# A change to a kernel

A Trainium2 kernel in Tile. Each change is traced through the code before it is run; then its result is given, and at the end why.

## The inputs

From the reference program:

~~~python
D_MODEL = 1024
BATCH = 1
SEQ = 256
DEPTH = 1
ATTN_HEADS = 8
ATTN_KV_HEADS = 2
ATTN_GROUP = ATTN_HEADS // ATTN_KV_HEADS
ATTN_HEAD_DIM = 64
ATTN_WIDTH = ATTN_HEADS * ATTN_HEAD_DIM
KV_WIDTH = ATTN_KV_HEADS * ATTN_HEAD_DIM
WINDOW = 128
ATTN_BLOCK = 128
HGRN_HEADS = 4
HGRN_DK = 128
HGRN_DV = 128
HGRN_WIDTH = HGRN_HEADS * HGRN_DK
HGRN_V_WIDTH = HGRN_HEADS * HGRN_DV
HGRN_CHUNK = 32
N_BRANCHES = 2
IN_WIDTH = ATTN_WIDTH + 2 * KV_WIDTH + 2 * HGRN_WIDTH + 2 * HGRN_V_WIDTH + N_BRANCHES * D_MODEL
PEER_HEADS = 8
PEER_N_KEYS = 128
PEER_N_EXPERTS = PEER_N_KEYS * PEER_N_KEYS
PEER_KEY_DIM = 128
PEER_TOPK = 16
PEER_TOKEN_BLOCK = 128
EPS = 1e-6
MASK_VALUE = -1e30
N_MEM = 256
D_MIX = D_MODEL
D_A = D_MIX // 4
D_B = D_MIX // 4
D_C = D_MIX // 2
H_A = 4
H_B = 4
H_C = 4
DH_A = D_A // H_A
DH_B = D_B // H_B
DH_C = D_C // H_C
CHUNK = 128
CONV_B = 31
CONV_C = 4
CONV_F = 3
N_XHEADS = 4
DH_X = D_MODEL // N_XHEADS
D_FF = ((8 * D_MODEL // 3 + 255) // 256) * 256
def setup_inputs(seed=0):
    out = dict(first_inputs(seed))
    for name, value in second_inputs(seed + 1).items():
        if name != "x":
            out[name + "_2"] = value
    return out
def setup_inputs(seed=0):
    import zlib
    import numpy as np
    out = dict(_drawn_inputs(seed))
    spreads = {}
    factors = {'hgrn_lb_logits': 3.351,
     'norm_mix_g_2': 2.989,
     'b_igate_2': 64.0,
     'ln_a_g_2': 8.0,
     'ln_a_b_2': 8.0,
     'conv_b_b_2': 4.061,
     'gn_b_g_2': 8.0,
     'gn_b_b_2': 8.0,
     'conv_c_b_2': 3.574,
     'hn_c_g_2': 7.824,
     'skip_c_2': 8.0,
     'norm_x_g_2': 8.0,
     'norm_mem_g_2': 8.0,
     'norm_ffn_g_2': 11.962,
     'conv_f_b_2': 17.227,
     'final_g_2': 7.844}
    for name, (base, spread) in spreads.items():
        noise = np.random.default_rng([zlib.crc32(name.encode()), seed]).standard_normal(out[name].shape)
        drawn = base * np.exp(spread * noise) if base else spread * noise
        out[name] = __import__('jax').numpy.asarray(drawn.astype(out[name].dtype))
    for name, factor in factors.items():
        out[name] = (out[name] * factor).astype(out[name].dtype)
    return out
~~~

## The kernel

This version passes the check below. Parts that the changes do not touch are left out, as marked.

~~~python
from contextlib import ExitStack
import numpy as np
import concourse.bass as bass
import concourse.tile as tile
from concourse import mybir
import concourse._compat as _compat
def _quiet(msg, *args, **kwargs):
    pass
_compat.warn_once_per_call_stack = _quiet
_compat.log.warn_once_per_call_stack = _quiet
try:
    bass.log.warn_once_per_call_stack = _quiet
except Exception:
    pass
F32 = mybir.dt.float32
# ... lines 16 to 19 left out
OP = mybir.AluOpType
AX = mybir.AxisListType
PSUM = bass.MemoryType.PSUM
T = 256
D = 1024
NC8 = 8
EPS = 1e-6
LN_EPS = 1e-5
DFF = 2816
NFF = DFF // 128
# ... lines 30 to 62 left out
for _i in range(1, NFF + 1):
    SEQ2 += ([f"ug{_i}", f"uv{_i}"] if _i < NFF else []) + ([f"dn{_i - 2}"] if _i > 1 else [])
SEQ2 += [f"dn{NFF - 1}"]
# ... lines 66 to 77 left out
for _n, _w in (("lag", 256), ("lab", 256), ("bs", 256), ("wq", 512), ("wk", 512), ("wv", 512), ("ws", 512),
               ("gw", 64), ("gb", 8), ("gx", 8), ("gm", 8), ("gf", 8), ("gz", 8),
# ... lines 80 to 87 left out
class Clock:
# ... lines 89 to 101 left out
    def new(self, ap):
        t = ap.tensor
        if ap.name not in self.floor:
            ring = self.ring.setdefault(t.tag, [])
            f = 0.0
            if len(ring) >= (t.tag_meta.bufs or 1):
                old = ring.pop(0)
                f = max([r[4] for r in self.writes.pop(old, [])] + [r[4] for r in self.reads.pop(old, [])] + [0.0])
# ... lines 110 to 136 left out
    def add(self, e, cost, out, ins, done=0.0):
# ... lines 138 to 164 left out
def halves(ap):
    if len(ap.shape) == 3:
        return ap.rearrange("p e (n k) -> p e k n", k=2)
    return ap.rearrange("p (n k) -> p k n", k=2)
def plain(ap):
    return ap.rearrange("p (k n) -> p k n", k=2)
def _agree(out, a, k):
# ... lines 172 to 176 left out
    def f(v):
# ... lines 178 to 181 left out
        return plain(v)
    return f(out), [f(v) for v in a], {n: f(v) for n, v in k.items()}
class Engine:
    def __init__(self, clock, key, real):
        self._clock, self._key, self._real = clock, key, real
    def __getattr__(self, name):
        f = getattr(self._real, name)
        def call(out, *a, **k):
# ... lines 190 to 196 left out
            else:
                cost = self._cost(name, _free(out), a, k)
                self._clock.add(self._key, cost, out, ins)
                acc = k.get("accum_out")
                if acc is not None:
                    self._clock.add(self._key, 0.0, acc, [])
            return r
        return call
    def _cost(self, name, n, a, k):
# ... lines 206 to 209 left out
        aps = sum(isinstance(v, bass.AP) for v in list(a[1:]) + [k.get("scale")])
# ... lines 211 to 217 left out
        if self._key == "S":
            aps = sum(isinstance(k.get(v), bass.AP) for v in ("scale", "bias"))
# ... lines 220 to 228 left out
class Slots:
    def __init__(self, Q, V, S, pool, seq, srcs):
        self.Q, self.V, self.S, self.pool, self.seq, self.srcs = Q, V, S, pool, seq, srcs
# ... lines 232 to 235 left out
            t = self.pool.tile([128, 1024], F32, name="wraw", bufs=RAW_BUFS)
# ... lines 237 to 248 left out
    def pre_l(self, k):
        while self.nl <= min(k, len(self.seq) - 1):
# ... lines 251 to 253 left out
            t = self.pool.tile([128, 1024], F32R, name="wl", bufs=3)
            n = self.nl
            self.V.tensor_tensor(t, self.raw.pop(n), self.hi[n].bitcast(F32), op=OP.subtract)
            self.lo[n] = t
            self.nl += 1
            self.dma(n + RAW_BUFS)
    def take(self, name):
        n = self.i
        assert self.seq[n] == name, (self.seq[n], name)
        self.i += 1
        if name in PLAIN:
            return self.raw[n]
        return self.hi.pop(n), self.lo.pop(n)
# ... lines 267 to 273 stand in the diff
                                                       ("PE", nc.tensor), ("Q", nc.sync))]
    es = ExitStack()
    es.enter_context(tc.manual_schedule())
    con = es.enter_context(tc.tile_pool(name="con", bufs=1))
    wp = es.enter_context(tc.tile_pool(name="wp", bufs=3))
    ps = es.enter_context(tc.tile_pool(name="ps", bufs=2, space=PSUM))
    def pool(name, side=None):
        e = ExitStack()
        kw = {"side": side} if side else {}
        return e, e.enter_context(tc.tile_pool(name=name, bufs=1, reuse_waits="tile", **kw))
    srcs = {("1", n): w1[i] for n, i in W1.items()}
    srcs.update({("2", n): w2[i] for n, i in W2.items()})
    srcs.update({("u", j): uT[j] for j in range(NKEY)})
    srcs.update({("v", j): vT[j] for j in range(NKEY)})
# ... lines 288 to 291 left out
    nc.scalar.dma_start(sm, smalls)
    for c in range(0, 8, 2):
        Q.dma_start(x[:, c:c + 2], xT[:, c:c + 2])
# ... lines 295 to 297 left out
    def cs(name, i=None):
        o, w = SM[name] if name in SM else S2[name]
        t = sm if name in SM else later_["s2t"]
        return t[:, o:o + w] if i is None else t[:, o + i:o + i + 1]
# ... lines 302 to 310 left out
    V.memset(ones_d, 1.0 / D)
    ident = con.tile([128, 128], F32, name="ident")
    G.iota(ident, pattern=[[1, 128]], base=0, channel_multiplier=-1, allow_small_or_imprecise_dtypes=True)
    V.tensor_scalar(ident, ident, 0.0, None, op0=OP.is_equal)
    warm = ps.tile([128, 128], F32, name="aux")
    for _ in range(WARM):
        nc.tensor.matmul(warm, ident, ident, start=True, stop=True)
# ... lines 318 to 390 left out
        return ps.tile([128, T], F32, name="mm")
# ... lines 392 to 395 left out
    def slot(name, mm, evac):
        i = W.i
        bank_v = paired[0] and vs.n > 0
        paired[0] = bank_v
        if bank_v:
            vs.take(1)
        w = W.take(name)
        p = mm(w)
        paired[0] = False
        W.done(i)
        W.pre_l(i + 2)
        step()
        clock.at(0.0)
        if evac is not None:
            evac(p)
        if bank_v:
            vs.put(1)
    def form2(a, tag="mm", order=halves):
# ... lines 414 to 429 left out
    def form2h(a):
        def mm(w):
# ... lines 432 to 436 left out
            return halves(p)
        return mm
    def form1(a, pv, i, e, width):
        ah, al = a
        def mm(w):
            wh, wl = w
            for t in range(2):
                ts = slice(t * 128, (t + 1) * 128)
                for cc in range(e):
# ... lines 446 to 450 left out
                    PE.matmul(o, ah[:, c, ts], h, start=first, stop=False, skip_group_check=True)
                    PE.matmul(o, al[:, c, ts], h, start=False, stop=False, skip_group_check=True)
                    PE.matmul(o, ah[:, c, ts], l, start=False, stop=last, skip_group_check=True)
                if t == 0:
                    half()
            return [halves(p) for p in pv]
        return mm
    def pair(names, a, evacs, then=None, block=1, order=range(8), key=None, tokens=halves):
# ... lines 459 to 500 left out
    def acc_new():
        return [ps.tile([128, 2, T], F32, name="v", bufs=4) for _ in range(4)]
    def formv(acc, a, first, last):
        ah, al = map(in_turn, a)
        def mm(w):
            wh, wl = w
            for n in range(8):
                s = slice(n * 128, (n + 1) * 128)
                o = by_two(acc[n // 2][:, n % 2])
                PE.matmul(o, wh[:, s], ah, start=first and n % 2 == 0, stop=False, skip_group_check=True)
                PE.matmul(o, wl[:, s], ah, start=False, stop=False, skip_group_check=True)
                PE.matmul(o, wh[:, s], al, start=False, stop=last and n % 2 == 1, skip_group_check=True)
                if n == 3:
                    half()
        return mm
    def formr(acc, a, first, last):
        ah, al = a
        def mm(w):
            wh, wl = w
            for t in range(2):
                ts = slice(t * 128, (t + 1) * 128)
                for h in range(2):
                    hs = slice(h * 512, (h + 1) * 512)
                    o = by_two(flat2(acc[2 * t + h]))
                    PE.matmul(o, ah[:, ts], in_turn(wh[:, hs]), start=first, stop=False, skip_group_check=True)
                    PE.matmul(o, ah[:, ts], in_turn(wl[:, hs]), start=False, stop=False, skip_group_check=True)
                    PE.matmul(o, al[:, ts], in_turn(wh[:, hs]), start=False, stop=last, skip_group_check=True)
                if t == 0:
                    half()
        return mm
    def flat2(p):
        return p.rearrange("p e t -> p (e t)")
    def split(hd, ld, src, scale=None):
        if scale is None:
            S.copy(hd, src)
            V.tensor_tensor(ld, src, hd.bitcast(F32), op=OP.subtract)
        else:
            S.activation(hd, src, AF.Copy, scale=scale)
            V.scalar_tensor_tensor(ld, src, scale, hd.bitcast(F32), op0=OP.mult, op1=OP.subtract)
    def stat_psum():
        return ps.tile([128, T], F32, name="aux")
    def stat_mm(pc, sqs, first=True, last=True):
        for k, q in enumerate(sqs):
            for t in range(2):
                PE.matmul(pc[:, t:t + 1], q[:, t * 128:(t + 1) * 128], ones_d,
                          start=first and k == 0 and t == 0, stop=last and k == len(sqs) - 1, skip_group_check=True)
    def stat_cols():
        return ps.tile([128, 8], F32, name="aux")
    def rsqrt_cols(dst, src, e, scale=1.0, E=None):
        vv = con.tile([128, 4], F32, name="rsv", bufs=2)[:, 0:_free(dst)]
        V.tensor_scalar(vv, src, scale, e, op0=OP.mult, op1=OP.add)
        rsqrt_of(dst, vv, E or V)
# ... lines 553 to 577 left out
    def rows_of(dst, cols, n=2):
        p = ps.tile([128, n, 128], F32, name="aux")
        for k in range(n):
            PE.transpose(p[:, k], cols[:, k:k + 1].to_broadcast([128, 128]), ident)
        S.copy(dst.rearrange("p (k t) -> p k t", t=128), p)
    def raw(c, src, g, turned=False):
        h, l = hh[0][:, c], hh[1][:, c]
        if turned:
            h, l, src = plain(h), plain(l), halves(src)
        S.activation(h, src, AF.Copy, scale=g[:, c:c + 1])
        V.scalar_tensor_tensor(l, src, g[:, c:c + 1], h.bitcast(F32), op0=OP.mult, op1=OP.subtract)
    class Norm:
        def __init__(self, turned=False):
            self.turned = turned
            self.rst = None
# ... lines 593 to 596 left out
        def settled(self):
            while self.rst is None or self.open:
                yield
        def chain(self, sqs, e=EPS):
            yield from xs.get(1)
            pst = stat_cols()
            stat_mm(pst, sqs())
            flags.add(("stat", id(self)))
            yield
            sd = con.tile([128, 2], F32, name="sd", bufs=2)
            rsqrt_cols(sd, pst[:, 0:2], e)
            yield
            xs.put(1)
            yield from self.rows(sd)
        def rows(self, sd):
            yield from xs.get(1)
            p = ps.tile([128, 2, 128], F32, name="aux")
            for k in range(2):
                PE.transpose(p[:, k], sd[:, k:k + 1].to_broadcast([128, 128]), ident)
            yield
            rst = con.tile([128, T], F32, name="rst")
            S.copy(rst.rearrange("p (k t) -> p k t", t=128), p)
            xs.put(1)
            self.rst = rst
            for f, late in self.wait:
                go(f(rst), late)
        def when(self, f, late=1):
            if self.rst is None:
                self.wait.append((f, late))
            else:
                go(f(self.rst), late)
        def to(self, dst, *fs, late=1):
            def ev(p):
                if self.rst is None and not self.normal:
                    S.copy(dst, p)
                    def scale(rst):
                        tt(dst, dst, rst, OP.mult)
# ... lines 634 to 638 left out
                    self.wait.append((scale, min(late, 1)))
# ... lines 640 to 642 left out
                else:
                    V.tensor_tensor(dst, p, self.rst, op=OP.mult)
# ... lines 645 to 647 left out
        def renorm(self, src, g, np_):
            while self.rst is None:
                yield
            ts = []
            for c in range(8):
                t = np_().tile([128, T], F32, name="nt", bufs=8)
                V.scalar_tensor_tensor(t, src[:, c], g[:, c:c + 1], self.rst, op0=OP.mult, op1=OP.mult)
# ... lines 655 to 658 left out
        def renorm_to(self, src, g, pool, dst, flag):
            while self.rst is None:
                yield
            for c in range(8):
                t = pool.tile([128, T], F32, name="nt", bufs=3)
                V.scalar_tensor_tensor(t, src[:, c], g[:, c:c + 1], self.rst, op0=OP.mult, op1=OP.mult)
# ... lines 665 to 668 left out
        def write(self, must=False):
# ... lines 670 to 673 left out
            for c, t in enumerate(self.ts):
                h, l = hh[0][:, c], hh[1][:, c]
                if self.turned:
                    h, l, t = plain(h), plain(l), halves(t)
# ... lines 678 to 680 left out
    class Sums:
        def __init__(self, np_):
            self.np_ = np_
            self.sum = np_.tile([128, T], F32, name="ssum")
            self.n = 0
        def sq(self, src, **kw):
            t = self.np_.tile([128, T], F32, name="sq1", bufs=2)
            S.activation(t, src, AF.Square, **kw)
            return t
        def add(self, src):
            if self.n == 0:
                S.activation(self.sum, src, AF.Square)
            else:
                G.tensor_tensor(self.sum, self.sum, self.sq(src), op=OP.add)
            self.n += 1
        def finish(self, src):
            t = self.sq(src)
            p = stat_cols()
            stat_mm(p, [self.sum, t])
            return p
    def residual(n, sums, g, scale=None, key=None, turned=False):
        def ev(p):
            if key is not None:
                need((key, n))
            if scale is None:
                V.tensor_tensor(x[:, n], x[:, n], p, op=OP.add)
            else:
                V.scalar_tensor_tensor(x[:, n], p, scale, x[:, n], op0=OP.mult, op1=OP.add)
            if n < 7:
                def later():
                    raw(n, x[:, n], g, turned)
                    sums.add(x[:, n])
                    yield
                go(later())
            else:
                raw(n, x[:, n], g, turned)
                sums.last = sums.sq(x[:, n])
# ... lines 718 to 724 stand in the diff
    n1_ = Norm()
    sq = bp.tile([128, 8, T], F32, name="sq", tag="t8b")
    for c in range(8):
        raw(c, x[:, c], cs("g1"))
        if c in (1, 3):
            W.pre_h(c // 2)
            W.pre_l(c // 2)
        if c % 2:
            G.tensor_tensor(sq[:, c - 1:c + 1], x[:, c - 1:c + 1], x[:, c - 1:c + 1], op=OP.mult)
    W.pre_h(2)
    for c in range(2, 8, 2):
        V.tensor_tensor(sq[:, 0:2], sq[:, 0:2], sq[:, c:c + 2], op=OP.add)
    bias = bp.tile([128, 8, T], F32, name="bias", tag="t8a")
    dist = bp.tile([128, T], F32, name="dist")
    G.iota(dist, pattern=[[-1, T]], base=128, channel_multiplier=1, allow_small_or_imprecise_dtypes=True)
    for h in range(8):
        G.tensor_scalar(bias[:, h], dist, -(2.0 ** (-(h + 1))), 0.0, op0=OP.mult, op1=OP.add)
    G.affine_select(bias, bias, pattern=[[0, 8], [-1, T]], compare_op=OP.is_ge, fill=-1e30, base=128,
                    channel_multiplier=1)
    G.affine_select(bias, bias, pattern=[[0, 8], [1, T]], compare_op=OP.is_gt, fill=-1e30, base=0,
                    channel_multiplier=-1)
# ... lines 746 to 750 left out
    G.affine_select(cm, cm, pattern=[[1, 128]], compare_op=OP.is_ge, fill=0.0, base=0, channel_multiplier=-1)
    cm3 = cm.rearrange("p (c i) -> p c i", i=32)
    G.affine_select(cm3, cm3, pattern=[[-32, 4], [0, 32]], compare_op=OP.is_ge, fill=0.0, base=0,
                    channel_multiplier=1)
# ... lines 755 to 760 left out
    def g_lb():
# ... lines 762 to 764 left out
        V.tensor_tensor(mx, cs("lb0"), cs("lb1"), op=OP.max)
        V.tensor_tensor(e0, cs("lb0"), mx, op=OP.subtract)
        V.tensor_tensor(e1, cs("lb1"), mx, op=OP.subtract)
# ... lines 768 to 771 left out
        V.tensor_tensor(e1, e0, e1, op=OP.add)
        V.reciprocal(e1, e1)
        V.tensor_tensor(lb, e0, e1, op=OP.mult)
# ... lines 775 to 782 left out
    def g_vt():
        yield from xs.get(1)
        pv = ps.tile([128, 2, 128], F32, name="aux")
        for b in range(2):
            PE.transpose(pv[:, b], vTt[:, b * 128:(b + 1) * 128], ident)
# ... lines 788 to 791 left out
    def g_attn(b):
# ... lines 793 to 817 left out
        V.tensor_reduce(mx, sc, axis=AX.X, op=OP.max)
        V.tensor_tensor(mx, mx, cs("sink"), op=OP.max)
        V.tensor_scalar(nm, mx, -1.0, None, op0=OP.mult)
        V.tensor_tensor(sk, cs("sink"), mx, op=OP.subtract)
        yield
        S.activation(sk, sk, AF.Exp)
        for h in range(4):
            S.activation(sc[:, h], sc[:, h], AF.Exp, bias=nm[:, h:h + 1], accum_out=sm_[:, h:h + 1])
        if b:
            yield
        for h in range(4, 8):
            S.activation(sc[:, h], sc[:, h], AF.Exp, bias=nm[:, h:h + 1], accum_out=sm_[:, h:h + 1])
        yield
        V.tensor_tensor(sm_, sm_, sk, op=OP.add)
        V.reciprocal(sm_, sm_)
        for h0 in range(0, 8, 4):
            V.tensor_tensor(sc[:, h0:h0 + 4], sc[:, h0:h0 + 4],
                            sm_[:, h0:h0 + 4, None].to_broadcast([128, 4, nk]), op=OP.mult)
# ... lines 836 to 841 left out
        for s, kb in items:
            yield from xs.get(1)
            pt = ps.tile([128, 4, 128], F32, name="aux")
            for i in range(4):
                PE.transpose(pt[:, i], sc[:, s * 4 + i, kb * 128:(kb + 1) * 128], ident)
# ... lines 847 to 875 left out
    def g_hgrn():
        yield from n1_.settled()
        S.activation(hf, hf, AF.Sigmoid)
        S.activation(eb, hq, AF.Tanh, scale=0.5)
# ... lines 880 to 885 left out
        V.scalar_tensor_tensor(hq, eb, 1.0, hq, op0=OP.add, op1=OP.mult)
# ... lines 887 to 890 left out
        V.tensor_tensor(ch(kd), ch(hb)[:, :, 31:32].to_broadcast([128, 32, 32]), ch(hb), op=OP.subtract)
        S.activation(ki, hb, AF.Exp, scale=-1.0)
        yield
        S.activation(kd, kd, AF.Exp)
        V.tensor_tensor(hq, hq, eb, op=OP.mult)
        V.tensor_tensor(ki, ki, hk, op=OP.mult)
        V.tensor_copy(dec.rearrange("p h c -> p (h c)"), ch(eb)[:, :, 31])
        yield
        V.tensor_tensor(hk, hk, kd, op=OP.mult)
# ... lines 900 to 904 left out
    def g_hpair(g):
# ... lines 906 to 915 left out
        for e, h in enumerate(hs):
            for t in range(2):
                PE.transpose(pk[:, 2 * e + t], hk[:, h, t * 128:(t + 1) * 128], ident)
# ... lines 919 to 939 left out
        def states(c0, c1):
            for c in range(c0, c1):
                t, r = divmod(c, 4)
# ... lines 943 to 953 left out
        for e, h in enumerate(hs):
            for t in range(2):
                PE.matmul(po[:, e, t * 128:(t + 1) * 128], hv[:, t, h * 128:(h + 1) * 128], aT[:, h, t],
                          start=e == 0 and t == 0, stop=False, skip_group_check=True)
# ... lines 958 to 961 left out
        for e, h in enumerate(hs):
            for c in range(1, 8):
                PE.matmul(po[:, e, c * 32:(c + 1) * 32], st[e, c - 1], hq[:, h, c * 32:(c + 1) * 32], start=False,
                          stop=e == 1 and c == 7, skip_group_check=True)
# ... lines 966 to 969 left out
        S.activation(s2, po, AF.Square)
# ... lines 971 to 973 left out
        pm = stat_cols()
# ... lines 975 to 979 left out
        sd = bp.tile([128, 4], F32, name="sdh", bufs=2)
        rsqrt_cols(sd, pm[:, 0:4], 16 * EPS, 4.0)
# ... lines 982 to 985 left out
        for i in range(4):
            PE.transpose(p[:, i], sd[:, i:i + 1].to_broadcast([128, 128]), ident)
        yield
        s2 = p.rearrange("p (e t) i -> p e (t i)", e=2)
        V.scalar_tensor_tensor(o, o, cs("hgn"), s2, op0=OP.mult, op1=OP.mult)
# ... lines 991 to 996 left out
    def g_hg():
        for g in range(2):
            S.activation(hb[:, 2 * g:2 * g + 2], hg[:, 2 * g:2 * g + 2], AF.Tanh, scale=0.5)
        yield
        V.scalar_tensor_tensor(hg, hb, 1.0, hg, op0=OP.add, op1=OP.mult)
# ... lines 1002 to 1016 left out
    go(n1_.chain(lambda: [sq[:, 0], sq[:, 1]]))
    go(n1_.renorm(x, cs("g1"), lambda: bp))
    pair([n1("ak"), n1("av")], h1, [n1_.to(kT), n1_.to(vTt, g_vt)], block=4)
    go(g_lb())
    def slot1(n, evac, f=None):
        n1_.write()
        slot(n1(n), f or form2(h1), evac)
# ... lines 1024 to 1031 left out
    for j in range(4):
        slot(n1(f"hq{j}"), form2(h1), copy_to(hq[:, j]))
    take_v()
    pvv = [ps.tile([128, 512], F32, name="v", bufs=4) for _ in range(2)]
    for i in range(4):
        if i == 1:
            go(g_hgrn())
        def ev(p):
            for t in range(2):
                S.copy(plain(hv[:, t]), p[t])
            flags.add("hv")
            vs.put(2)
        slot(n1(f"hi{i}"), form1(h1, pvv, i, 2, 512), ev if i == 3 else None)
    for j in range(4):
        slot(n1(f"hg{j}"), form2(h1), copy_to(hg[:, j]))
    go(g_hg())
    def tanh_to(dst):
        return lambda p: S.activation(dst, p, AF.Tanh, scale=0.5)
    for n in range(8):
        slot(n1(f"ga{n}"), form2(h1), tanh_to(ga[:, n]))
    for i in range(4):
        gs = ga[:, 2 * i:2 * i + 2]
        need(("attn", 0), ("attn", 1))
        slot(n1(f"pa{i}"), form2h((yH, yL)), lambda p, gs=gs: [V.scalar_tensor_tensor(
# ... lines 1056 to 1081 left out
    for n in GP:
        i = int(n[2])
        if n[0] == "g":
            slot(n1(n), form2(h1), tanh_to(gh[:, i]))
        else:
            need(("hgrn", 0), ("hgrn", 1))
            slot(n1(n), form2h((hH, hL)), merge(i))
    sums = Sums(bp)
    pair([n1("wo0"), n1("wo1")], (mH, mL), [residual(n, sums, cs("g2"), 0.5, turned=True) for n in range(2)], key="m1")
    for n in range(2, 8):
        slot(n1(f"wo{n}"), form2((mH, mL)), residual(n, sums, cs("g2"), 0.5, turned=True))
    drain()
    if stop == "x1":
        b1.close()
        return finish_out()
# ... lines 1097 to 1099 left out
    go(n2_.chain(lambda: [sums.sum, sums.last]))
    go(n2_.renorm(x, cs("g2"), lambda: peer["tk"][1]))
# ... lines 1102 to 1118 left out
    G.iota(iota, pattern=[[1, 128]], base=0, channel_multiplier=0, allow_small_or_imprecise_dtypes=True)
# ... lines 1120 to 1172 left out
    for kind, n in PQ_ORDER[2:]:
# ... lines 1174 to 1228 left out
        V.tensor_scalar(a, ps_, 4, None, op0=OP.logical_shift_right)
        V.tensor_scalar(b, ps_, 15, None, op0=OP.bitwise_and)
        V.tensor_scalar(p0, ps_, 2, None, op0=OP.logical_shift_right)
        V.tensor_scalar(p1, ps_, 3, None, op0=OP.bitwise_and)
        V.tensor_scalar(fm, ps_, 64.0, None, op0=OP.is_ge)
# ... lines 1234 to 1238 left out
        V.tensor_tensor(f1, f1, af[1], op=OP.subtract)
        V.tensor_tensor(f0, f0, fm, op=OP.mult)
        V.tensor_tensor(f1, f1, fm, op=OP.mult)
        V.tensor_tensor(af[0], af[0], f0, op=OP.add)
        V.tensor_tensor(af[1], af[1], f1, op=OP.add)
# ... lines 1244 to 1344 left out
    acc = acc_new()
# ... lines 1346 to 1366 left out
    n2x, np2 = pool("n2", "right")
    kvx, kv = pool("kv", "right")
# ... lines 1369 to 1394 left out
    G.affine_select(sel, sel, pattern=[[1, 4], [0, 128]], compare_op=OP.is_equal, fill=0.0, base=0,
                    channel_multiplier=-1)
# ... lines 1397 to 1400 left out
    def g_mem():
# ... lines 1402 to 1411 left out
        sd = np2.tile([128, 2], F32, name="sd", bufs=2)
# ... lines 1413 to 1416 left out
        rst = np2.tile([128, T], F32, name="std")
# ... lines 1418 to 1435 left out
    G.affine_select(wsT, wsT, pattern=[[0, 4], [1, 128]], compare_op=OP.is_ge, fill=0.0, base=0, channel_multiplier=-1)
# ... lines 1437 to 1444 left out
    n2 = lambda n: ("2", n)
# ... lines 1446 to 1483 left out
        slot(n, fmp if n in PLAIN else fm, copy_to(mk[:, i]))
# ... lines 1485 to 1487 left out
    sq = mp.tile([128, 8, T], F32, name="sq", tag="yH")
# ... lines 1489 to 1507 left out
        r1 = np2.tile([128, T], F32, name="std")
# ... lines 1509 to 1520 left out
    def gates():
# ... lines 1522 to 1525 left out
        for t in range(2):
            ts = slice(t * 128, (t + 1) * 128)
            for c in range(8):
                PE.matmul(p[:, t], h3[0][:, c, ts], gw[:, c], start=t == 0 and c == 0, stop=False, skip_group_check=True)
                PE.matmul(p[:, t, 0:8], h3[1][:, c, ts], gw[:, c, 0:8], start=False, stop=t == 1 and c == 7,
                          skip_group_check=True)
        go(g_gt(p), P_GT)
    def g_gt(p):
        z = mp.tile([128, 2, 8], F32, name="gz")
# ... lines 1535 to 1545 left out
        S.activation(ya, ya, AF.Exp, scale=-1.0)
# ... lines 1547 to 1550 left out
        V.scalar_tensor_tensor(zf, zf, 0.0, yu, op0=OP.min, op1=OP.subtract)
# ... lines 1552 to 1581 left out
        S.activation(emt, col[:, :, 1], AF.Exp, scale=-1.0)
# ... lines 1583 to 1601 left out
    def g_xc(h):
# ... lines 1603 to 1605 left out
        ccw = cs("ccw")[:, 4 * h:4 * h + 4]
        S.activation(xa, xc, AF.Identity, scale=ccw[:, 3:4], bias=cs("ccb", h))
# ... lines 1608 to 1611 left out
        S.activation(sg, xa, AF.Tanh, scale=0.5)
        yield "V"
        V.scalar_tensor_tensor(xa, sg, 1.0, xa, op0=OP.add, op1=OP.mult)
# ... lines 1615 to 1624 left out
        G.tensor_scalar(sk[h], xa, cs("skp", h), 0.5, op0=OP.mult, op1=OP.mult)
        yield "S"
        S.activation(qT[h], p[:, 0], AF.Copy, scale=0.5 * 128.0 ** -0.5)
        S.activation(kT[h], p[:, 1], AF.Copy, scale=0.5)
        S.activation(kx[:, h], p2[:, 2], AF.Copy, scale=0.5)
# ... lines 1630 to 1633 left out
    def ev_tanh(dst, key, scale=0.5):
        def g():
            S.activation(dst, dst, AF.Tanh, scale=0.5)
# ... lines 1637 to 1647 left out
    V.tensor_scalar(cbw2, cs("cbw"), 0.5, None, op0=OP.mult)
    yp = [mp.tile([128, T], F32, name=f"yp{i}") for i in range(2)]
    def g_confp(i):
        w = cbw2[:, 31 * i:31 * i + 31]
        G.memset(yp[i], 0.0)
        for s in range(31 - NPOOL, 31):
            t = mp.tile([128, T], F32, name="pt", bufs=4)
            S.activation(t[:, s:], yb[i][:, :T - s], AF.Copy, scale=w[:, 30 - s:31 - s])
# ... lines 1656 to 1659 left out
    def g_conf(i):
        w = cbw2[:, 31 * i:31 * i + 31]
        y = mp.tile([128, T], F32, name="yc", bufs=2)
        S.activation(y, yb[i], AF.Identity, scale=w[:, 30:31], bias=cs("cbb", i))
# ... lines 1664 to 1669 left out
        V.tensor_tensor(y, y, yp[i], op=OP.add)
# ... lines 1671 to 1673 left out
        PE.matmul(p, ones_v, y, start=True, stop=True)
        yield
        V.tensor_tensor(y, y, p, op=OP.subtract)
        xs.put(1)
        sq = mp.tile([128, T], F32, name="sqb", bufs=2)
        S.activation(sq, y, AF.Square)
        yield ("PE",)
        yield from xs.get(1)
        pv = stat_cols()
        for t in range(2):
            PE.matmul(pv[:, 2 * t:2 * t + 2], sq[:, t * 128:(t + 1) * 128], grp, start=True, stop=True)
        yield "G"
        sd = mp.tile([128, 4], F32, name="sdc", bufs=2)
        rsqrt_cols(sd, pv[:, 0:4], LN_EPS, E=G)
# ... lines 1688 to 1690 left out
        V.tensor_copy(wide, sd[:, :, None].to_broadcast([128, 4, 64]))
# ... lines 1692 to 1694 left out
        for t in range(2):
            PE.transpose(p[:, t], wide[:, 2 * t:2 * t + 2].rearrange("p g i -> p (g i)"), ident)
# ... lines 1697 to 1699 left out
        V.tensor_scalar(y, y, cs("gng", i), cs("gnb", i), op0=OP.mult, op1=OP.add)
        yield "S"
        S.activation(sq, y, AF.Tanh, scale=0.5)
        yield "V"
        V.scalar_tensor_tensor(y, sq, 1.0, y, op0=OP.add, op1=OP.mult)
# ... lines 1705 to 1711 left out
    def g_gmlp():
# ... lines 1713 to 1717 left out
        for t in range(2):
            S.activation(tj, gv[:, t], AF.Square, bias=m[:, t:t + 1], accum_out=va_[:, t:t + 1])
        yield "G"
        rsqrt_cols(va_, va_, LN_EPS, 1.0 / T, G)
# ... lines 1722 to 1724 left out
        G.tensor_tensor(gv, gv, c2("lag")[:, None, :].to_broadcast([128, 2, T]), op=OP.mult)
        G.tensor_tensor(gv, gv, c2("lab")[:, None, :].to_broadcast([128, 2, T]), op=OP.add)
        yield ("PE",)
        yield ("PE",)
        for a in range(2):
# ... lines 1730 to 1739 left out
            V.tensor_tensor(sa, pa, bsv[:, None, :].to_broadcast([128, 2, 128]), op=OP.add)
# ... lines 1741 to 1748 left out
    def g_cell(h):
# ... lines 1750 to 1763 left out
        for c in range(2):
            S.activation(E[:, c], pm[:, c * 128:(c + 1) * 128], AF.Exp, scale=-1.0, bias=col[:, c, 0, h:h + 1])
        S.activation(qw, pm[:, 128:T], AF.Exp, scale=-1.0, bias=mc)
        xs.put(1)
        G.affine_select(E, E, pattern=[[0, 2], [1, 128]], compare_op=OP.is_ge, fill=0.0, base=0,
                        channel_multiplier=-1)
# ... lines 1770 to 1773 left out
        V.tensor_tensor(E, E, pS, op=OP.mult)
# ... lines 1775 to 1793 left out
        for c in range(2):
            S.activation(hc[:, c, h], pn[:, c, 0:128], AF.Copy, scale=den[:, c:c + 1], accum_out=mu[:, c, h:h + 1])
# ... lines 1796 to 1799 left out
        for c in range(2):
            S.activation(tj, hc[:, c, h], AF.Square, bias=mu[:, c, h:h + 1], accum_out=va[:, h, c:c + 1])
        yield "G"
        rsqrt_cols(va[:, h], va[:, h], LN_EPS, 1.0 / 128, G)
# ... lines 1804 to 1809 left out
        for c in range(2):
            PE.transpose(p[:, c], hc[:, c, h], ident)
        yield "V"
        V.scalar_tensor_tensor(sk[h], p.rearrange("p c t -> p (c t)"), cs("hng", h), sk[h], op0=OP.mult, op1=OP.add)
# ... lines 1814 to 1821 left out
    def ev_av(p):
        for t in range(2):
            S.activation(gv[:, t], p[t], AF.Gelu, scale=c2_[:, t:t + 1], accum_out=gm[:, t:t + 1])
# ... lines 1825 to 1836 left out
    def mv_slot(i):
        n, e = divmod(i, 2)
        if e == 0:
            mvp[n] = bank()
            if not mvt:
                mvt.append(kv.tile([128, 2, D], F32, name="mv", tag="xm"))
# ... lines 1843 to 1847 left out
        slot(n2(f"mv{i}"), form1(hm, mvp[n], e, 4, T), ev if e else None)
    pair([n2("xc0"), n2("xc1")], h3, [ev_xc(0), ev_xc(1)])
    gates()
    for h in range(2, 4):
        slot(n2(f"xc{h}"), f3, ev_xc(h))
# ... lines 1853 to 1855 left out
    for k, n in enumerate(MIX + FILL):
        kind, i = n[:2], int(n[2])
# ... lines 1858 to 1860 left out
        if kind == "bg":
            slot(n2(n), f3, ev_tanh(yb[i], ("bg", i)))
        elif kind == "ba":
            slot(n2(n), f3, ev_ba(i))
        elif kind == "av":
            if i == 0:
                while n3_.rst is None:
                    step(True)
                pvv = bank()
            slot(n2(n), form1(h3, pvv, i, 4, T), ev_av if i else None)
        elif kind == "oc":
            slot(n2(n), f3, ev_tanh(so[:, i], ("oc", i)))
        elif kind == "au":
            slot(n2(n), f3, ev_au(i))
        elif kind == "mk":
# ... lines 1876 to 1880 left out
    sums = Sums(np2)
    pair([n2("wo0"), n2("wo1")], (mix["yH"], yL), [residual(n, sums, cs("gx"), key="x3") for n in range(2)],
         order=(0, 1, 4, 5, 6, 7, 2, 3), key="m2")
    for n in range(2, 8):
        slot(n2(f"wo{n}"), form2((mix["yH"], yL)), residual(n, sums, cs("gx"), key="x3"))
    drain()
    def closing(*pools):
        for p in pools:
            p.close()
    if stop == "x4":
        closing(mpx, kvx, n2x)
        return finish_out()
    n4_ = Norm()
    go(n4_.chain(lambda: [sums.sum, sums.last]))
# ... lines 1895 to 1901 left out
    def ev_xq(n):
        h, e = divmod(n, 2)
        return n4_.to(xq[h][:, e], *([lambda: g_xattn(h, xq[h])] if e else []))
    def g_xattn(h, q):
# ... lines 1906 to 1914 left out
        V.tensor_reduce(mx, p, axis=AX.X, op=OP.max)
        V.tensor_scalar(mx, mx, -1.0 / 16, None, op0=OP.mult)
        for t in range(2):
            S.activation(pr[:, t], p[:, t], AF.Exp, scale=1.0 / 16, bias=mx[:, t:t + 1], accum_out=sm_[:, t:t + 1])
# ... lines 1919 to 1926 left out
        for t in range(2):
            for m in range(2):
                PE.transpose(pt[:, m, t * 128:(t + 1) * 128], pr[:, t, m * 128:(m + 1) * 128], ident)
# ... lines 1930 to 1948 left out
    pair([n2("xq0"), n2("xq1")], h4, [ev_xq(0), ev_xq(1)])
    for n in range(2, 8):
        slot(n2(f"xq{n}"), form2(h4), ev_xq(n))
    for i in range(4, 8):
        mv_slot(i)
    sums = Sums(np2)
    pair([n2("xo0"), n2("xo1")], (oH, oL), [residual(n, sums, cs("gf")) for n in range(2)], key="xo")
    for n in range(2, 8):
        slot(n2(f"xo{n}"), form2((oH, oL)), residual(n, sums, cs("gf")))
    drain()
    if stop == "x5":
        closing(cax, kvx, n2x)
        return finish_out()
    n5_ = Norm()
    go(n5_.chain(lambda: [sums.sum, sums.last]))
    cax.close()
    ffx, fp = pool("fp")
    skip(fp, GAP_FP)
# ... lines 1967 to 1973 stand in the diff
        w = cs("cfw")[:, 3 * n:3 * n + 3]
        for s in range(1, 3):
            tap(a, p, w, 3, s)
        S.activation(a, a, AF.Gelu)
        flags.add(("ug", n))
        yield
    def g_uv(n, p):
        yield from until(("ug", n))
        a = fa.pop(n)
        V.tensor_tensor(a, a, p, op=OP.mult)
        ah = fp.tile([128, T], F32R, name="fah", bufs=3)
        al = fp.tile([128, T], F32R, name="fal", bufs=3)
        split(ah, al, a)
        ap_[n] = (ah, al)
        flags.add(("ff", n))
    def conv0(n, p):
        a = fp.tile([128, T], F32, name="fa", bufs=4)
        S.activation(a, p, AF.Identity, scale=cs("cfw")[:, 3 * n + 2:3 * n + 3], bias=cs("cfb", n))
        fa[n] = a
        return a
    def ev_ug(n):
        if n5_.normal:
            return lambda p: go(g_ug(n, conv0(n, p), p))
        z = fp.tile([128, T], F32, name=f"fr{n}")
        return n5_.to(z, lambda: g_ug(n, conv0(n, z), z))
    def ev_uv(n):
        if n5_.normal:
            return lambda p: go(g_uv(n, p))
        z = fp.tile([128, T], F32, name=f"fv{n}")
        return n5_.to(z, lambda: g_uv(n, z))
    pair([n2("ug0"), n2("uv0")], h5, [ev_ug(0), ev_uv(0)])
    for n in range(1, NFF + 1):
        if n < NFF:
            for k, ev in (("ug", ev_ug), ("uv", ev_uv)):
                if n >= NMUST:
                    need("h5")
                if "h5" in flags:
                    h5, n5_.normal = h5n, True
# ... lines 2012 to 2048 stand in the diff
    return np.ascontiguousarray(np.asarray(v).reshape(n, 128).T)
def _form2(w):
    kk, n = w.shape
    return w.reshape(kk // 128, 128, n // 128, 128).transpose(2, 1, 0, 3).reshape(n // 128, 128, kk)
def _form1(w):
    kk, n = w.shape
    e = 1024 // n
    return w.reshape(8 // e, e, 128, n).transpose(0, 2, 1, 3).reshape(8 // e, 128, 1024)
def pack(inp):
    g = {k: np.asarray(v) for k, v in inp.items()}
    out = {}
    out["xT"] = np.ascontiguousarray(g["x"][0].T.reshape(8, 128, T).transpose(1, 0, 2))
    sm = np.zeros((128, NSM), np.float32)
    s2 = np.zeros((128, NS2), np.float32)
    def put(name, a):
        o, w = SM[name] if name in SM else S2[name]
        (sm if name in SM else s2)[:, o:o + w] = a
    put("g1", _cols(g["norm_mix_g"][0], 8))
    put("g2", _cols(g["norm_ffn_g"][0], 8))
    put("lb0", _cols(g["hgrn_lb_logits"][0], 4))
    put("lb1", _cols(g["hgrn_lb_logits"][1], 4))
    put("hgn", _cols(g["hgrn_norm_g"][0], 1))
    put("sink", np.broadcast_to(g["attn_sinks"][0], (128, 8)))
    put("g3", _cols(g["norm_mix_g_2"][0], 8))
    put("g4", _cols(g["norm_final_g"], 8))
    put("gx", _cols(g["norm_x_g_2"][0], 8))
    put("gm", _cols(g["norm_mem_g_2"][0], 8))
# ... lines 2076 to 2081 stand in the diff
    aq = aq.reshape(D, 2, 4, 64).transpose(0, 2, 1, 3).reshape(D, 512)
    pa = g["w_attn_proj"][0].reshape(2, 4, 64, D).transpose(1, 0, 2, 3).reshape(512, D)
    t = {}
    for n, a in (("ak", ak), ("av", av)):
        t[n] = _form2(a)[0]
    for n, a in (("aq", aq), ("hf", hf), ("hq", hq), ("hg", hg), ("ga", ga), ("gh", gh),
                 ("wo", g["w_out"][0]), ("pq", g["w_peer_q"][0])):
        for i, b in enumerate(_form2(a)):
            t[f"{n}{i}"] = b
    for i, b in enumerate(_form1(hi)):
        t[f"hi{i}"] = b
    for n, a in (("pa", pa), ("ph", g["w_hgrn_proj"][0])):
        f = _form2(a)
        for i in range(4):
            t[f"{n}{i}"] = np.concatenate([f[2 * i], f[2 * i + 1]], axis=1)
    out["w1"] = np.ascontiguousarray(np.stack([t[n] for n in W1]))
    out["memT"] = np.ascontiguousarray(g["mem_2"][0].T.reshape(8, 128, T).transpose(1, 0, 2))
    def taps(a, n):
        kk = a.shape[0]
        return a.reshape(kk, n, 128).transpose(2, 1, 0).reshape(128, n * kk)
# ... lines 2102 to 2109 left out
    put("cfw", taps(g["conv_f_w_2"][0], NFF))
    put("cfb", _cols(g["conv_f_b_2"][0], NFF))
# ... lines 2112 to 2114 left out
    put2("lag", np.broadcast_to(g["ln_a_g_2"][0], (128, 256)))
    put2("lab", np.broadcast_to(g["ln_a_b_2"][0], (128, 256)))
    put2("bs", np.repeat(g["b_s_2"][0].reshape(2, 2, 128).transpose(1, 0, 2).reshape(2, 256), 64, axis=0))
    for n, a in (("wq", "w_q_c_2"), ("wk", "w_k_c_2"), ("wv", "w_v_c_2")):
        put2(n, g[a][0].transpose(1, 0, 2).reshape(128, 512))
    put2("ws", g["w_s_2"][0].transpose(2, 0, 1).reshape(128, 512))
    w = g["w_in_2"][0]
    put2("gw", w[:, 2048:2056].reshape(8, 128, 8).transpose(1, 0, 2).reshape(128, 64))
    put2("gb", np.broadcast_to(np.concatenate([g["b_igate_2"][0], g["b_fgate_2"][0]]), (128, 8)))
    out["smalls2"] = s2
# ... lines 2125 to 2127 left out
    for n, a in (("au", w[:, 0:256]), ("ba", w[:, 512:768]), ("bg", w[:, 768:1024]), ("xc", w[:, 1024:1536]),
                 ("oc", w[:, 1536:2048]), ("mk", kvw[:, :D]), ("wo", g["w_out_2"][0]), ("xq", g["w_xq_2"][0]),
# ... lines 2130 to 2134 left out
    for n in range(4):
        for i, b in enumerate(_form1(kvw[:, D + 256 * n:D + 256 * (n + 1)])):
            t[f"mv{2 * n + i}"] = b
    for i in range(NFF):
        t[f"dn{i}"] = g["w_down_2"][0][i * 128:(i + 1) * 128]
    out["w2"] = np.ascontiguousarray(np.stack([t[n] for n in W2]))
    out["keysT"] = np.ascontiguousarray(g["peer_keys"][0].transpose(3, 1, 0, 2).reshape(128, 16, 128))
    out["uT"] = np.ascontiguousarray(
        g["peer_u"][0].reshape(128, 128, 8, 128).transpose(1, 3, 2, 0).reshape(128, 128, 1024))
    out["vT"] = np.ascontiguousarray(g["peer_v"][0].reshape(128, 128, D).transpose(1, 0, 2))
    return out
def kernel(**inputs):
    import concourse.bacc as bacc
    from concourse.bass_utils import run_bass_kernel_spmd
    arrays = pack(inputs)
# ... lines 2150 to 2158 stand in the diff
~~~

## The check

Each version is built for the chip and then run in the instruction-level simulator with its race detector on. The run must end, and the outputs must be finite and agree with the reference within bounds. A version can fail by a data race, a semaphore race, a deadlock, NaN or inf, wrong values, a read of memory that it has not written, or a refusal by the build. The simulator fills memory that was never written with NaN and refuses most reads of bytes that still belong to an earlier tile. Tile gives a tile its slot at its first write; tiles of one tag take their slots in the order in which the code first writes them, while other ready work may be reordered; a deadlock over slots is found when the kernel is built. The race detector takes semaphore waits and drains, with what follows from them, as order. Queue order serves between TensorE's matmuls and transposes, except in the row-tile case below; on another engine it does not order a compute instruction's write after an earlier compute instruction's read, whatever the distance. It also counts as data races, when nothing orders them, two engines on one PSUM bank and 32-partition quadrant, reads included; two matmuls from different row tiles of one tiling mode into one bank and quadrant; and two Pool instructions in which different Q7 cores both read or both write the same 16 partitions, the cores being counted from each operand's start partition. A wait on an engine's compute instruction covers its earlier compute instructions. Most reads of SBUF or PSUM bytes last written under another tensor's name are refused, padding included.

## Change 1, to the kernel above

~~~diff
--- before.py
+++ after.py
@@ -267,7 +267,7 @@
     def done(self, n):
         if self.raw.pop(n, None) is not None:
             self.dma(len(self.seq))
-def build(tc, xT, memT, smalls, smalls2, w1, keysT, uT, vT, w2, outT, stop=None):
+def build(tc, xT, memT, smalls, smalls2, gzr, w1, keysT, uT, vT, w2, outR, stop=None):
     nc = tc.nc
     clock = Clock()
     V, S, G, PE, Q = [Engine(clock, k, e) for k, e in (("V", nc.vector), ("S", nc.scalar), ("G", nc.gpsimd),
@@ -718,7 +718,7 @@
         return ev
     def finish_out():
         drain()
-        nc.sync.dma_start(outT, x)
+        nc.sync.dma_start(outR, x.rearrange("p c t -> p (c t)").rearrange("p (a b) -> p a b", a=2))
         es.close()
     b1, bp = pool("b1")
     skip(bp, GAP_B1)
@@ -1967,7 +1967,14 @@
     h5n = (fp.tile([128, 8, T], F32R, name="h5H"), fp.tile([128, 8, T], F32R, name="h5L"))
     go(n5_.renorm_to(x, cs("gf"), fp, h5n, "h5"))
     h5 = hh
-    acc = acc_new()
+    gz = fp.tile([128, D], F32, name="gz")
+    nc.gpsimd.dma_start(gz, gzr)
+    acc = []
+    def stream(c):
+        k, n = divmod(c % 4, 2)
+        for t in range(2):
+            o = halves(flat2(acc[2 * t + c // 4]))[:, k, n * 128:(n + 1) * 128]
+            PE.matmul(o, x[:, c, t * 128:(t + 1) * 128], ident, start=c % 4 == 0, stop=False, skip_group_check=True)
     fa = {}
     ap_ = {}
     def g_ug(n, a, p):
@@ -2012,37 +2019,32 @@
                 slot(n2(f"{k}{n}"), form2(h5), ev(n))
         if n >= 2:
             need(("ff", n - 2))
-            slot(n2(f"dn{n - 2}"), formv(acc, ap_.pop(n - 2), n == 2, False), None)
+            if n == 2:
+                acc += acc_new()
+                for c in range(8):
+                    stream(c)
+            slot(n2(f"dn{n - 2}"), formr(acc, ap_.pop(n - 2), False, False), None)
     need(("ff", NFF - 1))
-    slot(n2(f"dn{NFF - 1}"), formv(acc, ap_.pop(NFF - 1), False, True), None)
-    sums = Sums(np2)
-    pst = stat_cols()
-    z = fp.tile([128, 8, T], F32, name="z")
-    sq = fp.tile([128, 8, T], F32, name="sq")
-    def square(c):
-        V.tensor_tensor(x[:, c], x[:, c], halves(acc[c // 2][:, c % 2]), op=OP.add)
-        S.activation(sq[:, c], x[:, c], AF.Square)
-    for c in range(0, 8, 2):
-        square(c)
-        square(c + 1)
-        if 2 <= c:
-            V.tensor_tensor(sq[:, c - 1], sq[:, c - 1], sq[:, c - 2], op=OP.add)
-            stat_mm(pst, [sq[:, c - 1]], c == 2, False)
-    for c in range(6, 8):
-        stat_mm(pst, [sq[:, c]], False, c == 7)
-    if stop == "x6":
-        closing(ffx, kvx, n2x)
-        return finish_out()
-    for c in range(8):
-        S.activation(z[:, c], x[:, c], AF.Copy, scale=cs("gz", c))
+    slot(n2(f"dn{NFF - 1}"), formr(acc, ap_.pop(NFF - 1), False, True), None)
+    z = fp.tile([128, 2, D], F32, name="z")
+    junk = fp.tile([128, 512], F32, name="junk")
+    sq4 = np2.tile([128, 2, 2], F32, name="sq4")
+    for i in range(4):
+        t, h = divmod(i, 2)
+        p = halves(flat2(acc[i]))
+        S.activation(junk, flat2(acc[i]), AF.Square, accum_out=sq4[:, t, h:h + 1])
+        V.tensor_tensor(plain(z[:, t, h * 512:(h + 1) * 512]), p, plain(gz[:, h * 512:(h + 1) * 512]), op=OP.mult)
     sd = np2.tile([128, 2], F32, name="sd", bufs=2)
-    rsqrt_cols(sd, pst[:, 0:2], EPS)
-    rst = np2.tile([128, T], F32, name="std")
-    rows_of(rst, sd)
-    for c in range(0, 8, 2):
-        (G if c == 4 else V).tensor_tensor(z[:, c:c + 2], z[:, c:c + 2], rst[:, None, :].to_broadcast([128, 2, T]),
-                                           op=OP.mult)
-        nc.sync.dma_start(outT[:, c:c + 2], z[:, c:c + 2])
+    V.tensor_tensor(sd, sq4[:, :, 0], sq4[:, :, 1], op=OP.add)
+    rsqrt_cols(sd, sd, EPS, 1.0 / D)
+    for i in range(4):
+        t, h = divmod(i, 2)
+        zs = z[:, t, h * 512:(h + 1) * 512]
+        if h:
+            S.activation(zs, zs, AF.Copy, scale=sd[:, t:t + 1])
+        else:
+            V.tensor_scalar(zs, zs, sd[:, t:t + 1], None, op0=OP.mult)
+        nc.sync.dma_start(outR[:, t, h * 512:(h + 1) * 512], zs)
     closing(ffx, kvx, n2x)
     es.close()
 def _cols(v, n):
@@ -2076,6 +2078,7 @@
     put("gf", _cols(g["norm_ffn_g_2"][0], 8))
     put("gz", _cols(g["final_g_2"], 8))
     out["smalls"] = sm
+    out["gzr"] = np.ascontiguousarray(np.broadcast_to(g["final_g_2"].reshape(1, D), (128, D)).astype(np.float32))
     w = g["w_in"][0]
     o = np.cumsum([0, 512, 128, 128, 512, 512, 512, 512, 1024, 1024])
     aq, ak, av, hq, hf, hi, hg, ga, gh = [w[:, o[i]:o[i + 1]] for i in range(9)]
@@ -2150,9 +2153,9 @@
     nc = bacc.Bacc("TRN2", target_bir_lowering=False, num_devices=1)
     args = {n: nc.dram_tensor(f"{n}_dram", a.shape, mybir.dt.from_np(a.dtype), kind="ExternalInput").ap()
             for n, a in arrays.items()}
-    outT = nc.dram_tensor("outT_dram", (128, 8, T), F32, kind="ExternalOutput").ap()
+    outR = nc.dram_tensor("outR_dram", (128, 2, D), F32, kind="ExternalOutput").ap()
     with tile.TileContext(nc) as tc:
-        build(tc, outT=outT, **args)
+        build(tc, outR=outR, **args)
     r = run_bass_kernel_spmd(nc, [{f"{n}_dram": a for n, a in arrays.items()}], core_ids=[0])
-    got = r.results[0]["outT_dram"]
-    return np.ascontiguousarray(got.transpose(2, 1, 0).reshape(1, T, D))
+    got = r.results[0]["outR_dram"]
+    return np.ascontiguousarray(got.transpose(1, 0, 2).reshape(1, T, D))
~~~

### Trace

1. The diff, in order.
   - `build` takes `gzr` and `outR` in place of `outT`.
   - `finish_out` (only with `stop`) writes `outR` from a reshaped `x`.
   - The `fp` section loads `gz` [128,1024] by a gpsimd DMA, sets `acc = []`, and defines `stream(c)`: PE matmuls of `x` against `ident` into the "v" banks.
   - At n == 2, `acc_new()` and eight `stream` calls come first, then `formr` replaces `formv` for dn0 to dn21.
   - The tail gets `z` [128,2,D], `junk` [128,512] and `sq4` [128,2,2]. It computes squares with `accum_out`, a multiply by `gz`, an rsqrt on `sd` [128,2], four scalings and four stores.
   - `pack` adds `gzr`; `kernel` declares `outR` (128,2,D) and transposes (1,0,2).

2. Names and shapes of the interface. `build(tc, outR=outR, **args)` passes every key of `arrays`, and `out["gzr"]` matches the parameter `gzr`. Its shape (128,1024) fp32 equals `gz`. `_cols(g["final_g_2"], 8)` already treats the vector as 1024 values, so `reshape(1, D)` is legal. Token t*128+p sits at `outR[p, t]`; `transpose(1, 0, 2)` gives [2,128,1024], and the reshape puts it at row t*128+p.

3. Which column of a PSUM bank holds which channel under `formr`? The bodies of `in_turn` and `by_two` are left out. Their combined effect is fixed by the old reader: `square` added `halves(acc[...])` to `x[:, c]`, so position 2n+k held moving column k*128+n for a 256-wide operand. With `k=2` and 512 columns, position 2n+k holds column h*512 + k*256 + n of the weight. Partition p of `acc[2*t+h]` is token t*128+p, because the stationary operand is `ah[:, ts]`. `a` is in plain token order: `conv0` reads a halves view into it, and the taps shift along it.

4. Does `stream` place the residual in the same positions?
   - c=0: k,n=0,0; `acc[0]` and `acc[2]`, positions 0,2,..,254, channels 0..127 (k=0, n=0..127).
   - c=1: k,n=0,1; positions 256..510 even, channels 128..255.
   - c=2: k=1, odd positions 1..255, channels 256..383.
   - c=6: `acc[1]` and `acc[3]`, k=1, n=0; channels 512+256 = 768 onward, which is 6*128.
   - c=7: k=1, n=1; channels 896..1023.

   The product `x[:, c, ts].T @ ident` is [128 tokens,128 channels], matching. `ident` is fp32, with 1.0 where the iota is 0. Both operands are fp32 in SBUF on 128 partitions, the output fp32 in PSUM, 128 columns inside one bank.

5. Accumulation flags. `start=c % 4 == 0` fires once per bank: c=0 for `acc[0]`, `acc[2]`; c=4 for `acc[1]`, `acc[3]`. Can that start wipe something? The PSUM page of the Trainium skill says a first matmul clears the bits of the whole 2 KiB bank on the written quadrants, and later ones overwrite where the bit is clear. So c=1,2,3 overwrite their own disjoint columns and set bits, and after four writes all 512 columns are set on all quadrants. Every dn `formr` has `first=False`, so dn0, dn10 and dn21 all add. No bank sees a second start. The strided output sets only the columns addressed, and the four sets make up 512.

6. Slots of tag "v". `acc_new` makes four tiles with bufs=4. First writes come in the order 0, 2, 1, 3, and each needs one slot. Formerly the tiles were made earlier but first written at dn0, in this same place of the slot sequence; the new position of the call does not move the first write past any other slot. Could the order 0,2,1,3 block? Four slots serve four tiles, with no wait among them. The internals of `vs` are left out, and the number of "v" tiles is unchanged.

7. Is `x` final when `stream` reads it? The last writes are `residual(n, sums, cs("gf"))` on VectorE, before `drain()`. After that only `renorm_to` reads `x`; the old `square` that wrote it is gone. Tile orders PE behind the VectorE writes, so the residual is the right one.

8. Operands of `formr`. `ap_.pop` gives F32R `ah`, `al` of [128,256]; stationary slices are 128 wide. `wh`, `wl` are [128,1024], moving slices 512, which is the limit for one bank. `dn` tiles hold w_down rows on partitions and output channels along the row, so token by channel is the correct product. The three terms are hi·hi, hi·lo and lo·hi. `mm` returns None and `evac` is None, as `slot` allows.

9. The tail's readers. For i=0: t,h=0,0; ScalarE squares `flat2(acc[0])` into `junk` with the sum in `sq4[:, 0, 0:1]`; VectorE then reads the same bank. Is that a bank conflict of two readers? Tile serializes any same-bank pair of two engines within a tensor, so it is ordered. i=3 gives `acc[3]`, `sq4[:, 1, 1:2]`. VectorE has one PSUM input, `p`; `gz` is in SBUF. `plain(z[...])` and `plain(gz[...])` index column k*256+n against position 2n+k, matching step 3. `junk` is rewritten only by ScalarE and never read.

10. The norm. `sd` = sum of two halves per token, all four `sq4` entries written. `rsqrt_cols(sd, sd, EPS, 1.0 / D)` forms sum/1024 + 1e-6 in `vv` before writing `sd`, the mean that `ones_d` produced formerly. Scaling uses `sd[:, t:t + 1]`, per partition = per token. The h=0 slices go to VectorE, h=1 to ScalarE, on disjoint columns, and each store follows its scaling by a tracked dependency.

11. `gz` bytes. The DMA covers all 128 x 1024 values under the name `gz`, and the tail reads them much later through a Tile dependency. Its slot may have belonged to a tile of the closed pool; `reuse_waits="tile"` and the earlier `drain()` leave only older work to wait for. Nothing later must run before it, so no cycle forms.

12. Space. In `fp`, 8 + 8 KiB (`z`, `sq`) becomes 4 + 8 + 2 KiB, less by 2 KiB. In `np2`, `sq4` adds a padded few tens of bytes, while the other tags were already there. The total of the phases is left out and cannot be formed. Removed: `stat_cols`, `rows_of` and the `std` tile; none of their waits guarded something that remains.

13. Weighing. The riskiest new access is the strided `stream` write sharing banks with `formr`; `start=c % 4 == 0` and the `[:, k, n * 128:(n + 1) * 128]` view close it. What stays open is unprinted: `in_turn`/`by_two` at 512 columns, `_agree`, and the pool total. The printed lines give no fault, so the forecast is that the version will pass.

Verdict before the run: it passes the check (chance of passing: 84 in 100).

### Result

The version passed the check.

## Why change 1 passed

A near version deadlocked:

~~~text
DeadlockException: Deadlock detected!
Tile v_14243 (needed by I-14244, InstMatmult from kernel.py::192) is waiting for a slot of tag 'v' (without tag= or offset=, a tile's tag is its name) of pool 'ps' (bufs=4); all of that tag's slots are held by v_14130, v_14131, v_14132, v_14133.
Tile wraw_14315 (needed by I-14316, InstDMACopy from kernel.py::192) is waiting for a slot of tag 'wraw' (without tag= or offset=, a tile's tag is its name) of pool 'wp' (bufs=4); all of that tag's slots are held by wraw_14114, wraw_14200, wraw_14235, wraw_14272.
If the tiles on a line above must be live at the same time, raise bufs= for their tag or give some of them another tag.
[cut]
~~~

From that version to this one:

~~~diff
--- before.py
+++ after.py
@@ -1970,5 +1970,5 @@
     gz = fp.tile([128, D], F32, name="gz")
     nc.gpsimd.dma_start(gz, gzr)
-    acc = acc_new()
+    acc = []
     def stream(c):
         k, n = divmod(c % 4, 2)
@@ -1976,6 +1976,4 @@
             o = halves(flat2(acc[2 * t + c // 4]))[:, k, n * 128:(n + 1) * 128]
             PE.matmul(o, x[:, c, t * 128:(t + 1) * 128], ident, start=c % 4 == 0, stop=False, skip_group_check=True)
-    for c in range(8):
-        stream(c)
     fa = {}
     ap_ = {}
@@ -2022,4 +2020,8 @@
         if n >= 2:
             need(("ff", n - 2))
+            if n == 2:
+                acc += acc_new()
+                for c in range(8):
+                    stream(c)
             slot(n2(f"dn{n - 2}"), formr(acc, ap_.pop(n - 2), False, False), None)
     need(("ff", NFF - 1))
~~~

The easiest place to break was the point at which the four "v" accumulators take their slots. `acc_new()` makes four tiles of a tag with `bufs=4`, and nothing reads them until the tail, after dn21. The first `stream` matmuls therefore occupy the whole tag for the rest of the feed-forward part.

The near version ran `for c in range(8): stream(c)` before `pair([n2("ug0"), n2("uv0")], ...)`. Its message has `v_14243` waiting for a matmul while `v_14130` to `v_14133` hold all four slots. Four consecutive ids fit one `acc_new()` call. `v_14243` is likely a bank of that pair or of an early ug/uv slot, since their allocation is left out. The waiting `wraw_14315` is likely the weight stream stalled behind it.

This version keeps `acc = []` until `if n == 2:`, and there calls `acc_new()` and streams directly before `slot(n2(f"dn{n - 2}"), formr(...))`. The accumulators are first written where the old `formv` for dn0 wrote them. The rule that a tile gets its slot at its first write comes from the check's text, and the slot shortage from the message.

The numbers hold too. Each bank gets one start, at c=0 or c=4, and the other `stream` calls fill its remaining columns before `formr` adds with `first=False`. This follows the PSUM page's `has_written` rule.

The trace in hindsight. The forecast was right. Step 6 decided it: the first write of the "v" tiles stays at dn0. Its question asked only whether the order 0, 2, 1, 3 could block, and it never asked which earlier slots need "v" banks. The near version shows that this is the danger. Step 13 called the strided, bank-sharing write the riskiest access; the near run points to slot timing instead.

Recounted: 16 KiB becomes 14 KiB in `fp`; c=7 covers channels 896 to 1023.

Step 3 inferred the layout from the old reader because `in_turn` and `by_two` are left out. The result settles this, `_agree` and the pool total for the simulator. A chip run is not run.

To carry over. When a change seeds long-lived PSUM accumulators that take all of a tag's slots with an extra first matmul, check that no other user of that tag needs a slot between this first write and the accumulators' last read, because the slot is taken at the first write and not at the `tile()` call.
